# A change to a kernel

A Trainium2 kernel in Tile for eight cores. Each change is traced through the code before it is run; then its result is given, and at the end why.

## The inputs

From the reference program:

~~~python
D_MODEL = 2048
BATCH = 1
SEQ = 256
DEPTH = 1
CHUNK = 64
Q_BLOCK = 128
MLA_HEADS = 8
MLA_Q_LORA = 512
MLA_KV_LORA = 256
MLA_NOPE = 128
MLA_ROPE = 64
MLA_V = 128
ROPE_THETA = 10000.0
FOX_HEADS = 8
FOX_HEAD_DIM = 128
D_FF = 4 * D_MODEL
EPS = 1e-6
OFF_CQ = 0
OFF_CKV = OFF_CQ + MLA_Q_LORA
OFF_KR = OFF_CKV + MLA_KV_LORA
OFF_FQ = OFF_KR + MLA_ROPE
OFF_FK = OFF_FQ + FOX_HEADS * FOX_HEAD_DIM
OFF_FV = OFF_FK + FOX_HEADS * FOX_HEAD_DIM
OFF_FF = OFF_FV + FOX_HEADS * FOX_HEAD_DIM
OFF_G = OFF_FF + FOX_HEADS
D_IN = OFF_G + 2 * D_MODEL
kernel_name = "hybrid_mla_fox_gated_block"
_drawn_inputs = setup_float32
def setup_float32(seed: int = 0) -> dict:
    key = jax.random.key(0)
    ks = jax.random.split(key, 20)
    f32 = jnp.float32
    def w(k, shape, fan_in):
        return jax.random.normal(k, shape, f32) * (fan_in ** -0.5)
    def gain(k, shape):
        return 1.0 + 0.02 * jax.random.normal(k, shape, f32)
    return {
        "x": jax.random.normal(ks[0], (BATCH, SEQ, D_MODEL), f32),
        "attn_norm": gain(ks[1], (DEPTH, D_MODEL)),
        "w_in": w(ks[2], (DEPTH, D_MODEL, D_IN), D_MODEL),
        "fox_f_bias": jax.random.uniform(ks[3], (DEPTH, FOX_HEADS), f32, 1.0, 6.0),
        "q_norm": gain(ks[4], (DEPTH, MLA_Q_LORA)),
        "w_uq": w(ks[5], (DEPTH, MLA_Q_LORA, MLA_HEADS * (MLA_NOPE + MLA_ROPE)), MLA_Q_LORA),
        "kv_norm": gain(ks[6], (DEPTH, MLA_KV_LORA)),
        "w_ukv": w(ks[7], (DEPTH, MLA_KV_LORA, MLA_HEADS * (MLA_NOPE + MLA_V)), MLA_KV_LORA),
        "w_mla_branch": w(ks[8], (DEPTH, MLA_HEADS * MLA_V, D_MODEL), MLA_HEADS * MLA_V),
        "w_fox_branch": w(ks[9], (DEPTH, FOX_HEADS * FOX_HEAD_DIM, D_MODEL), FOX_HEADS * FOX_HEAD_DIM),
        "w_out": w(ks[10], (DEPTH, D_MODEL, D_MODEL), D_MODEL),
        "mlp_norm": gain(ks[11], (DEPTH, D_MODEL)),
        "w_up": w(ks[12], (DEPTH, D_MODEL, D_FF), D_MODEL),
        "w_down": w(ks[13], (DEPTH, D_FF, D_MODEL), D_FF),
        "final_norm": gain(ks[14], (D_MODEL,)),
    }
def setup_float32(seed=0):
    import zlib
    import numpy as np
    out = dict(_drawn_inputs(seed))
    spreads = {}
    factors = {'attn_norm': 8.0, 'q_norm': 8.0, 'kv_norm': 8.0, 'mlp_norm': 9.471, 'final_norm': 7.739}
    for name, (base, spread) in spreads.items():
        noise = np.random.default_rng([zlib.crc32(name.encode()), seed]).standard_normal(out[name].shape)
        drawn = base * np.exp(spread * noise) if base else spread * noise
        out[name] = __import__('jax').numpy.asarray(drawn.astype(out[name].dtype))
    for name, factor in factors.items():
        out[name] = (out[name] * factor).astype(out[name].dtype)
    return out
def setup_inputs():
    return {k: jnp.asarray(v).astype(jnp.bfloat16) for k, v in setup_float32(0).items()}
~~~

## The kernel

This version passes the check below.

~~~python
import math
import numpy as np
import concourse.bass as bass
from concourse import mybir
from concourse.replica_groups import get_cc_xor_peer_info
BF = mybir.dt.bfloat16
HF = mybir.dt.float16
F32 = mybir.dt.float32
AF = mybir.ActivationFunctionType
OP = mybir.AluOpType
AX = mybir.AxisListType
P = 128
D = 2048
EPS = 1e-6
NEG = -1.0e30
CORES = ("core_a", "core_b", "hbm")
GROUPS = [list(range(8))]
LOGSET = "natural_log_exp_and_others"
SIGSET = "sigmoid_and_others"
def input_shard_spec():
    c = CORES
    return {
        "fox_f_bias": (None, c),
        "w_uq": (None, None, c),
        "w_ukv": (None, None, c),
        "w_mla_branch": (None, None, c),
        "w_fox_branch": (None, None, c),
        "w_out": (None, None, c),
        "mlp_norm": (None, c),
        "w_up": (None, None, c),
        "w_down": (None, c, None),
    }
def rope_table():
    pos = np.arange(256, dtype=np.float32)
    inv = 1.0 / (10000.0 ** (np.arange(0, 64, 2, dtype=np.float32) / 64))
    ang = inv[:, None] * pos[None, :]
    cos, sin = np.cos(ang), np.sin(ang)
    t = np.stack([cos, sin, -sin], axis=1)
    return t
def kernel(tc, ins, outs):
    nc = tc.nc
    sync_dep = mybir.DependencyInfo(mybir.DependencyClass.Sync, mybir.DependencyReason.DATA)
    chain = []
    def wload(out, in_, depth=4):
        d = nc.sync.dma_start(out=out, in_=in_)
        chain.append(d)
        if len(chain) > depth:
            tc.add_manual_dep(d.ins, chain[-1 - depth].ins.name, sync_dep, reason="load window")
        return d
    rope = nc.inline_tensor(rope_table().astype(np.float16), name="rope_table")
    eye8 = nc.inline_tensor(np.eye(8, dtype=np.float32), name="eye8")
    out_v = outs[0].rearrange("b (t p) d -> p (b t) d", p=P)
    x_v = ins["x"].rearrange("b (t p) d -> p (b t) d", p=P)
    win = ins["w_in"].rearrange("l (k p) n -> p (l k) n", p=P)
    def kview(name):
        return ins[name].rearrange("l (k p) n -> p (l k) n", p=P)
    with (
        tc.sbuf_pool(name="sb", bufs=1) as sb,
        tc.psum_pool(name="pa", bufs=4) as pa,
        tc.psum_pool(name="pt", bufs=2) as pt,
        tc.psum_pool(name="pq", bufs=2) as pq,
    ):
        def S(name, shape, dt=BF, tag=None):
            return sb.tile(shape, dt, name=name, tag=tag or name)
        def acc():
            return pa.tile([P, 512], F32, name="acc")
        def small():
            return pq.tile([P, 512], F32, name="small")
        wsrc = S("wsrc", [P, 512])
        nc.vector.memset(wsrc[:], 0.0)
        ident = S("ident", [P, P])
        nc.gpsimd.memset(ident[:], 0.0)
        nc.gpsimd.affine_select(out=ident[:], in_=ident[:], compare_op=OP.not_equal, fill=1.0,
                                base=0, pattern=[[-1, P]], channel_multiplier=1)
        epst = S("epst", [P, 1], F32)
        nc.gpsimd.memset(epst[:], EPS)
        gsta = S("gsta", [16, P])
        nc.scalar.dma_start(out=gsta[:], in_=ins["attn_norm"].rearrange("l (k p) -> (l k) p", p=P))
        nc.scalar.preload_act_table_set(LOGSET)
        pid = nc.sync.partition_id()
        pidp = nc.gpsimd.partition_id()
        pidv = nc.vector.partition_id()
        pida = nc.scalar.partition_id()
        xt = [S(f"xt{t}", [P, D]) for t in range(2)]
        for t in range(2):
            for i in range(2):
                sl = slice(1024 * i, 1024 * i + 1024)
                nc.sync.dma_start(out=xt[t][:, sl], in_=x_v[:, t, sl])
        def wslice(name, off, tag, after=None):
            w = S(name, [P, 16, P], tag=tag)
            for i in range(4):
                d = wload(w[:, 4 * i : 4 * i + 4, :], win[:, 4 * i : 4 * i + 4, bass.ds(off, 128)])
                if after is not None and i == 0:
                    tc.add_manual_dep(d.ins, after.ins.name, sync_dep, reason="exchange first")
            return w
        cs = S("cs", [P, 3, 256], HF)
        nc.sync.dma_start(out=cs[0:32], in_=rope[:])
        wc = wslice("wc", pid * 128 + ((pid + 1) >> 3) * 3008, "L0")
        gstb = S("gstb", [32, P])
        nc.vector.memset(gstb[:], 0.0)
        wg = [[S(f"wg{b}{i}", [P, 8, 256], tag=f"L{4 + 2 * b + i}") for i in range(2)] for b in range(2)]
        def load_gate(b, i0, i1, depth=4):
            for i in range(i0, i1):
                wload(wg[b][i // 2][:, 4 * (i % 2) : 4 * (i % 2) + 4, :], win[:, 4 * i : 4 * i + 4, bass.ds(pid * 256 + 3912 + 2048 * b, 256)], depth)
        for i, (nm, r0, n) in enumerate((("q_norm", 0, 4), ("kv_norm", 4, 2), ("mlp_norm", 6, 2))):
            nc.sync.dma_start(out=gstb[r0 : r0 + n, :], in_=ins[nm].rearrange("l (k p) -> (l k) p", p=P))
            if i < 2:
                load_gate(0, i, i + 1, 6)
        wuq = S("wuq", [P, 4, 192])
        wload(wuq[:], kview("w_uq"))
        wukv = S("wukv", [P, 2, 256])
        wload(wukv[:], kview("w_ukv"))
        def pslice(w, off, cuts, after=None):
            for a, b in zip(cuts, cuts[1:]):
                d = wload(w[:, a:b, :], win[:, bass.ds(8 * (pid & 1) + a, b - a), bass.ds((pid >> 1) * 256 + off, 256)])
                if after is not None and a == cuts[0]:
                    tc.add_manual_dep(d.ins, after.ins.name, sync_dep, reason="exchange first")
        wk, wq, wv = [S(nm, [P, 8, 256], tag=f"L{i}") for i, nm in ((1, "wk"), (2, "wq"), (3, "wv"))]
        pslice(wk, 1856, (0, 2))
        ones = S("ones", [P, P])
        nc.gpsimd.memset(ones[:], 1.0)
        U = S("U", [P, P])
        nc.gpsimd.memset(U[:], 1.0)
        nc.gpsimd.affine_select(out=U[:], in_=U[:], compare_op=OP.is_ge, fill=0.0,
                                base=0, pattern=[[1, P]], channel_multiplier=-1)
        Um = S("Um", [P, P])
        nc.gpsimd.memset(Um[:], 0.0)
        nc.gpsimd.affine_select(out=Um[:], in_=Um[:], compare_op=OP.is_ge, fill=-1.0,
                                base=0, pattern=[[1, P]], channel_multiplier=-1)
        mfox = S("mfox", [P, P])
        nc.gpsimd.memset(mfox[:], 0.0)
        nc.gpsimd.affine_select(out=mfox[:], in_=mfox[:], compare_op=OP.is_ge, fill=NEG,
                                base=0, pattern=[[-1, P]], channel_multiplier=1)
        mmla = S("mmla", [P, P])
        nc.gpsimd.memset(mmla[:], 0.0)
        nc.gpsimd.memset(mmla[0:64, 64:128], NEG)
        xc = S("xc", [P, 2, 256])
        for t in range(2):
            nc.gpsimd.tensor_copy(xc[:, t, :], xt[t][:, bass.ds(pidp * 256, 256)])
        def rsqrt_mean(out, in_, n, tmp):
            nc.scalar.activation(tmp, in_, AF.Ln, scale=1.0 / n, bias=epst[0 : in_.shape[0], 0:1])
            nc.scalar.activation(out, tmp, AF.Exp, scale=-0.5)
        cqa = S("cqa", [P, 2, 8, P], HF)
        oma = S("oma", [P, 8, 256])
        ofa = S("ofa", [P, 8, 256])
        ma = [[S(f"ma{t}{j}", [P, 8, P]) for j in range(2)] for t in range(2)]
        ha = [[S(f"ha{t}{j}", [P, 8, P]) for j in range(2)] for t in range(2)]
        ssa = [S(f"ssa{t}", [P, 8, 1], F32) for t in range(2)]
        pieces = [[(0, 64), (512, 64), (1024, 64), (1536, 64)], [(0, 64), (512, 64), (1024, 64), (1536, 32), (1792, 32)]]
        da = [[S(f"da{t}{j}", [P, 8, f]) for j, (_, f) in enumerate(pieces[t])] for t in range(2)]
        h3w = [S(f"h3w{t}", [P, 4 - t, 8, 66]) for t in range(2)]
        h3l = S("h3l", [P, 2, 8, 34])
        h3a = [[h3w[0][:, j] for j in range(4)], [h3w[1][:, j] for j in range(3)] + [h3l[:, j] for j in range(2)]]
        pkq = S("pkq", [P, 3, 256], HF)
        fss = S("fss", [P, 4], F32)
        nc.gpsimd.memset(fss[:, 0:1], EPS)
        h3s = [[S(f"h3{t}{j}", [P, f + 2]) for j, (_, f) in enumerate(pieces[t])] for t in range(2)]
        for t in range(2):
            for j, (_, f) in enumerate(pieces[t]):
                nc.gpsimd.memset(h3s[t][j][:, f + 1 : f + 2], 0.0)
        early = [[cqa], [pkq], [oma], [ofa], ssa] + [[m] for m in ma[0] + ma[1] + ha[0] + ha[1]]
        late = [[d] for d in da[0] + da[1]] + [h3a[0], h3a[1][0:3], h3a[1][3:5]]
        nc.gpsimd.tensor_copy(cs[32:64, 0:2, :], cs[0:32, 0:3:2, :])
        nc.gpsimd.tensor_copy(cs[64:96, 0:2, :], cs[0:32, 0:3:2, :])
        nc.gpsimd.tensor_copy(cs[96:128, 0:2, :], cs[0:32, 0:2, :])
        E = mybir.EngineType
        with tc.manual_schedule(engines={E.PE, E.DVE, E.Activation, E.Pool, E.SP}):
            slot = {}
            def opened(groups):
                return tc.collective(replica_groups=GROUPS, shared_outs=[s[:] for grp in groups for s in grp], sems=len(groups))
            def send(dst, src, **pattern):
                return cc.remote_dma_broadcast_einops(dst[:], src[:], remote_sem=slot[id(dst)], **pattern)
            def gather(*pairs):
                inc = sum(send(dst, src, repeat="R p f -> S p R f") for dst, src in pairs)
                cc.wait_inc(slot[id(pairs[0][0])], inc, acquire=[dst[:] for dst, _ in pairs])
            def to_pair(dst, src):
                for arm in tc.SwitchCoreId([E.Pool], n=512):
                    peer = get_cc_xor_peer_info(arm.logical, 1, node_id_4=arm.node_id_4)
                    cc.remote_dma(dst[:], src[:], remote_sem=slot[id(dst)], pid=peer.peer_pid, routing_id=peer.peer_routing_id, dma_engine_mask=peer.peer_dma_mask)
                cc.wait_inc(slot[id(dst)], 16, acquire=[dst[:]])
            with opened(early) as cc:
                slot.update((id(s), sem) for grp, sem in zip(early, cc.sems) for s in grp)
                def warm(n, w=512):
                    ps = small()
                    for _ in range(n):
                        nc.tensor.matmul(ps[:, 0:w], wsrc[:, 0:P], wsrc[:, 0:w], start=True, stop=True)
                g = S("g", [P, 24], F32)
                warm(5)
                ps = pt.tile([P, 16], BF, name="tp")
                nc.tensor.transpose(ps[:], gsta[:], ident[0:16, 0:16])
                nc.vector.tensor_copy(g[:, 0:16], ps[:])
                warm(4)
                xT = S("xT", [P, 16, 256], HF, tag="W1")
                junk = S("junk", [P, 512])
                junk2 = S("junk2", [P, 512])
                dgx = [S(f"dgx{t}", [P, P], HF) for t in range(2)]
                xps = {}
                ss4 = [S(f"ss4{t}", [P, 4], F32) for t in range(2)]
                rx = [S(f"rx{t}", [P, 1], F32) for t in range(2)]
                rxt = [S(f"rxt{t}", [P, 1], F32) for t in range(2)]
                def x_square(t, h):
                    a = xt[t][:, 1024 * h : 1024 * h + 512]
                    b = xt[t][:, 1024 * h + 512 : 1024 * h + 1024]
                    nc.scalar.activation(junk[:], a, AF.Square, accum_out=ss4[t][:, 2 * h : 2 * h + 1])
                    nc.vector.scalar_tensor_tensor(out=junk2[:], in0=b, scalar=1.0, in1=b, op0=OP.mult, op1=OP.mult, accum_out=ss4[t][:, 2 * h + 1 : 2 * h + 2])
                def x_sum(t):
                    nc.vector.tensor_reduce(out=rx[t][:], in_=ss4[t][:], axis=AX.X, op=OP.add)
                def x_rsqrt(t):
                    rsqrt_mean(rx[t][:], rx[t][:], D, rxt[t][:])
                def x_diag(t):
                    if t:
                        nc.scalar.mul(dgx[t][:], ident[:], rx[t][:, 0:1])
                    else:
                        nc.vector.tensor_scalar(dgx[t][:], ident[:], rx[t][:, 0:1], None, op0=OP.mult)
                def x_transpose(t):
                    for q in range(4):
                        ps = acc() if t == 0 else small() if q < 2 else pt.tile([P, 512], F32, name="tp")
                        for k in range(4):
                            kk = 4 * q + k
                            nc.tensor.matmul(ps[:, k * P : k * P + P], xt[t][:, kk * P : kk * P + P], dgx[t][:], start=True, stop=True)
                        xps[t, q] = ps
                def x_evac(t, q, act):
                    dst = xT[:, 4 * q : 4 * q + 4, t * P : t * P + P]
                    src = xps[t, q][:].rearrange("p (k q) -> p k q", k=4)
                    if act:
                        for k in range(4):
                            nc.scalar.mul(dst[:, k, :], src[:, k, :], g[:, 4 * q + k : 4 * q + k + 1])
                    else:
                        nc.vector.tensor_tensor(dst, src, g[:, 4 * q : 4 * q + 4].unsqueeze(2).broadcast_to((P, 4, P)), op=OP.mult)
                x_square(0, 0)
                x_square(0, 1)
                x_sum(0)
                x_square(1, 0)
                x_rsqrt(0)
                x_square(1, 1)
                x_diag(0)
                x_sum(1)
                x_transpose(0)
                x_rsqrt(1)
                x_evac(0, 0, False)
                x_diag(1)
                x_evac(0, 1, True)
                warm(1)
                x_transpose(1)
                x_evac(0, 2, False)
                x_evac(0, 3, False)
                x_evac(1, 0, False)
                x_evac(1, 1, True)
                x_evac(1, 2, False)
                x_evac(1, 3, True)
                def gate(b, ps, k0=0, k1=16):
                    for i in range(round(2 * k0), round(2 * k1)):
                        k, j = i // 2, i % 2
                        nc.tensor.matmul(ps[:, j * 256 : j * 256 + 256], wg[b][k // 8][:, k % 8, j * P : j * P + P], xT[:, k, :],
                                         start=i == 0, stop=k == 15, skip_group_check=True)
                th = [S(f"th{b}", [P, 2, 2, P]) for b in range(2)]
                def gate_sigmoid(b, src):
                    nc.scalar.activation(th[b][:].rearrange("p t j q -> p j t q"), src[:].rearrange("p (j t q) -> p j t q", j=2, t=2), AF.Sigmoid)
                def proj_T(w):
                    ps = acc()
                    for k in range(16):
                        nc.tensor.matmul(ps[:, 0:256], w[:, k, :], xT[:, k, :], start=k == 0, stop=k == 15)
                    return ps
                inc = 0
                for t in range(2):
                    ps = acc()
                    for k in range(16):
                        nc.tensor.matmul(ps[:, 0:P], wc[:, k, :], xT[:, k, t * P : t * P + P], start=k == 0, stop=k == 15)
                    cqm = S(f"cqm{t}", [P, P], HF)
                    cqop = nc.vector.tensor_copy(cqm[:], ps[:, 0:P])
                    inc += cc.remote_dma_broadcast_einops(cqa[:, t], cqm[:], remote_sem=slot[id(cqa)], repeat="R p f -> S p R f")
                    if t == 0:
                        gT = S("gT", [P, 32])
                        for a in range(4):
                            nc.vector.transpose(gT[32 * a : 32 * a + 32, :], gstb[:, 32 * a : 32 * a + 32])
                        nc.vector.tensor_copy(g[:, 16:24], gT[:, 0:8])
                cc.wait_inc(slot[id(cqa)], inc, acquire=[cqa[:]])
                xTh = S("xTh", [P, 8, 256], HF, tag="xt1")
                nc.gpsimd.tensor_copy(xTh[:], xT[:, bass.ds(8 * (pidp & 1), 8), :])
                sel = S("sel", [8, 1], F32)
                nc.sync.dma_start(out=sel[:], in_=eye8[:, bass.ds(pid, 1)])
                wo = [S(f"wo{i}", [P, 8, 256]) for i in range(2)]
                pslice(wk, 1856, (2, 4, 8), cqop)
                fb = S("fb", [P, 1])
                nc.sync.dma_start(out=fb[:], in_=ins["fox_f_bias"].broadcast_to((P, 1)))
                pslice(wq, 832, (0, 4, 8))
                pslice(wv, 2880, (0, 4, 8))
                load_gate(0, 2, 4)
                load_gate(1, 0, 4)
                wbr = {}
                for nm in ("w_mla_branch", "w_fox_branch"):
                    wbr[nm] = S(nm, [P, 8, 256])
                    for i in range(2 if nm == "w_mla_branch" else 0):
                        wload(wbr[nm][:, 4 * i : 4 * i + 4, :], kview(nm)[:, 4 * i : 4 * i + 4, :])
                wup = [S(f"wup{i}", [P, 2, 1024]) for i in range(8)]
                def load_rest():
                    for i in range(2):
                        d = wload(wbr["w_fox_branch"][:, 4 * i : 4 * i + 4, :], kview("w_fox_branch")[:, 4 * i : 4 * i + 4, :])
                        if i == 0:
                            tc.add_manual_dep(d.ins, sendop.ins.name, sync_dep, reason="exchange first")
                    for i in range(3):
                        wload(wo[i // 2][:, 4 * (i % 2) : 4 * (i % 2) + 4, :], kview("w_out")[:, 4 * i : 4 * i + 4, :])
                def load_up(a, b, after=None):
                    for i in range(a, b):
                        d = wload(wup[i // 2][:, i % 2, :], kview("w_up")[:, i, :])
                        if after is not None and i == a:
                            tc.add_manual_dep(d.ins, after.ins.name, sync_dep, reason="exchange first")
                psg = [acc(), None]
                gate(0, psg[0], 0, 8)
                wuqs = S("wuqs", [P, 4, 256], HF)
                for k in range(4):
                    nc.vector.tensor_scalar(wuqs[:, k, 0:192], wuq[:, k, :], g[:, 16 + k : 17 + k], 1.0 / math.sqrt(192.0), op0=OP.mult, op1=OP.mult)
                nc.vector.tensor_copy(wuqs[:, :, 192:224], wuqs[:, :, 160:192])
                nc.vector.tensor_copy(wuqs[:, :, 224:256], wuqs[:, :, 128:160])
                wukvs = S("wukvs", [P, 2, 256], HF)
                for k in range(2):
                    nc.vector.tensor_scalar(wukvs[:, k, :], wukv[:, k, :], g[:, 20 + k : 21 + k], None, op0=OP.mult)
                class Head:
                    def __init__(self, name, v, oT, sc=None):
                        self.name, self.v, self.oT, self.sc = name, v, oT, sc
                        self.ps, self.p, self.rs, self.dg, self.pps, self.pT, self.ops = {}, {}, {}, {}, {}, {}, {}
                    def soft(self, t):
                        n, ps, nk = self.name, self.ps[t], P * (t + 1)
                        nmx = S(f"nmx{n}{t}", [P, 1], F32)
                        rs = S(f"rs{n}{t}", [P, 1], F32)
                        p = S(f"p{n}{t}", [P, 256])
                        nc.vector.reduce_max(out=nmx[:], in_=ps[:, 0:nk], axis=AX.X, negate=True)
                        if self.sc is not None:
                            sc = self.sc[t]
                            nc.vector.tensor_tensor(nmx[:], nmx[:], sc, op=OP.mult)
                            nc.scalar.activation(p[:, 0:nk], ps[:, 0:nk], AF.Exp, bias=nmx[:, 0:1], scale=sc, accum_out=rs[:])
                        else:
                            nc.scalar.activation(p[:, 0:nk], ps[:, 0:nk], AF.Exp, bias=nmx[:, 0:1], accum_out=rs[:])
                        self.p[t], self.rs[t] = p, rs
                    def diag(self, t):
                        n = self.name
                        ri = S(f"ri{n}{t}", [P, 1], F32)
                        nc.vector.reciprocal(ri[:], self.rs[t][:])
                        dg = S(f"dg{n}{t}", [P, P])
                        nc.vector.tensor_scalar(dg[:], ident[:], ri[:, 0:1], None, op0=OP.mult)
                        self.dg[t] = dg
                    def trans(self, t):
                        pps = pt.tile([P, 512], F32, name="tp")
                        for kb in range(t + 1):
                            nc.tensor.matmul(pps[:, kb * P : kb * P + P], self.p[t][:, kb * P : kb * P + P], self.dg[t][:], start=True, stop=True)
                        self.pps[t] = pps
                    def evac(self, t):
                        nk = P * (t + 1)
                        pT = S(f"pT{self.name}{t}", [P, 256])
                        nc.vector.tensor_copy(pT[:, 0:nk], self.pps[t][:, 0:nk])
                        self.pT[t] = pT
                    def pv(self):
                        ops = small()
                        for t in range(2):
                            for kb in range(t + 1):
                                nc.tensor.matmul(ops[:, t * P : t * P + P], self.v[:, kb, :], self.pT[t][:, kb * P : kb * P + P], start=kb == 0, stop=kb == t)
                        return nc.scalar.copy(self.oT[:], ops[:, 0:256])
                selh = S("selh", [8, 1], HF)
                nc.vector.tensor_copy(selh[:], sel[:])
                sqq = S("sqq", [P, 4, 256])
                sqk = S("sqk", [P, 2, 256])
                nc.vector.tensor_tensor(sqk[:].rearrange("p k (t q) -> p k t q", t=2), cqa[:, :, 4:6, :].rearrange("p t k q -> p k t q"), cqa[:, :, 4:6, :].rearrange("p t k q -> p k t q"), op=OP.mult)
                nc.scalar.activation(sqq[:, 0:3].rearrange("p k (t q) -> p k t q", t=2), cqa[:, :, 0:3, :].rearrange("p t k q -> p k t q"), AF.Square)
                kra = S("kra", [64, 256], F32)
                krb = S("krb", [64, 256], F32)
                def k_rope(out, rows, i, eng=nc.vector):
                    eng.tensor_tensor(out.rearrange("p (t q) -> p t q", t=2), cqa[rows, :, 6, :], cs[rows, i, :].rearrange("p (t q) -> p t q", t=2), op=OP.mult)
                k_rope(krb[0:32, :], slice(32, 64), 1)
                k_rope(krb[32:64, :], slice(0, 32), 1)
                k_rope(kra[:], slice(0, 64), 0, nc.gpsimd)
                nc.gpsimd.tensor_tensor(sqq[:, 3:4].rearrange("p k (t q) -> p k t q", t=2), cqa[:, :, 3:4, :].rearrange("p t k q -> p k t q"), cqa[:, :, 3:4, :].rearrange("p t k q -> p k t q"), op=OP.mult)
                psa = acc()
                for k in range(4):
                    nc.tensor.matmul(psa[:, 0:256], wuqs[:, k, 128:256], cqa[:, :, k, :], start=k == 0, stop=k == 3)
                psb = small()
                for k in range(2):
                    nc.tensor.matmul(psb[:, 0:256], ones[:], sqk[:, k, :], start=k == 0, stop=k == 1)
                rkvb = S("rkvb", [P, 256], F32)
                rkvt = S("rkvt", [P, 256], F32)
                nc.scalar.activation(rkvt[:], psb[:, 0:256], AF.Ln, scale=1.0 / 256, bias=epst[:, 0:1])
                psk = small()
                for k in range(2):
                    nc.tensor.matmul(psk[:, 0:256], wukvs[:, k, 0:128], cqa[:, :, 4 + k, :], start=k == 0, stop=k == 1)
                psq = acc()
                for k in range(4):
                    nc.tensor.matmul(psq[:, 0:256], wuqs[:, k, 0:128], cqa[:, :, k, :], start=k == 0, stop=k == 3)
                krT = S("krT", [P, 256], HF)
                nc.vector.tensor_tensor(krT[0:64, :], kra[:], krb[:], op=OP.add)
                nc.scalar.copy(krT[64:128, :], krT[0:64, :])
                nc.scalar.activation(rkvb[:], rkvt[:], AF.Exp, scale=-0.5)
                qab = S("qab", [P, 256], HF)
                for i in range(2):
                    hp = slice(64 * i, 64 * i + 64)
                    nc.vector.tensor_tensor(qab[hp, :], psa[hp, 0:256], cs[hp, i, :], op=OP.mult)
                knT = S("knT", [P, 256], HF)
                nc.vector.tensor_tensor(knT[:], psk[:, 0:256], rkvb[:], op=OP.mult)
                qnT = S("qnT", [P, 256], HF)
                nc.scalar.copy(qnT[:], psq[:, 0:256])
                mv = S("mv", [P, 2, P])
                psv = small()
                for t in range(2):
                    for k in range(2):
                        nc.tensor.matmul(psv[:, t * P : t * P + P], cqa[:, t, 4 + k, :], wukvs[:, k, 128:256], start=k == 0, stop=k == 1)
                pc = pt.tile([P, 512], F32, name="tp")
                for t in range(2):
                    for k in range(2):
                        nc.tensor.matmul(pc[:, t : t + 1], sqk[:, k, t * P : t * P + P], ones[:, 0:1], start=k == 0, stop=k == 1)
                for t in range(2):
                    for k in range(4):
                        nc.tensor.matmul(pc[:, 2 + t : 3 + t], sqq[:, k, t * P : t * P + P], ones[:, 0:1], start=k == 0, stop=k == 3)
                fps = pt.tile([P, 512], F32, name="tp")
                for t in range(2):
                    nc.tensor.matmul(fps[:, t : t + 1], cqa[0:8, t, 7, :], selh[:], start=True, stop=True)
                def proj_pair(w, ps, i0=0, i1=16):
                    for h in range(2):
                        for k in range(max(i0 - 8 * h, 0), min(i1 - 8 * h, 8)):
                            nc.tensor.matmul(ps[:, h * 256 : h * 256 + 256], w[:, k, h * P : h * P + P], xTh[:, k, :], start=k == 0, stop=k == 7)
                psfk = acc()
                proj_pair(wk, psfk, 0, 4)
                rc = S("rc", [P, 4], F32)
                rct = S("rct", [P, 4], F32)
                nc.scalar.activation(rct[:, 0:2], pc[:, 0:2], AF.Ln, scale=1.0 / 256, bias=epst[:, 0:1])
                nc.scalar.activation(rct[:, 2:4], pc[:, 2:4], AF.Ln, scale=1.0 / 512, bias=epst[:, 0:1])
                nc.scalar.activation(rc[:], rct[:], AF.Exp, scale=-0.5)
                fbf = S("fbf", [P, 1], F32)
                nc.vector.tensor_copy(fbf[:], fb[:])
                z = S("z", [P, 2], F32)
                nc.vector.tensor_scalar(z[:], fps[:, 0:2], fbf[:, 0:1], None, op0=OP.add)
                za = S("za", [P, 2], F32)
                nc.vector.scalar_tensor_tensor(out=za[:], in0=z[:], scalar=-1.0, in1=z[:], op0=OP.mult, op1=OP.min)
                ze = S("ze", [P, 2], F32)
                nc.scalar.activation(ze[:], za[:], AF.Exp)
                nc.scalar.activation(ze[:], ze[:], AF.Ln, bias=1.0)
                sp = S("sp", [P, 2], F32)
                nc.vector.tensor_scalar(sp[:], z[:], -1.0, 0.0, op0=OP.mult, op1=OP.max)
                for t in range(2):
                    nc.scalar.mul(mv[:, t, :], psv[:, t * P : t * P + P], rc[:, t : t + 1])
                omT = S("omT", [P, 256])
                M = Head("m", mv, omT, [rc[:, 2 + t : 3 + t] for t in range(2)])
                for t in range(2):
                    nk = P * (t + 1)
                    ps = acc()
                    nc.tensor.matmul(ps[:, 0:nk], qab[:, t * P : t * P + P], krT[:, 0:nk], start=True, stop=False)
                    nc.tensor.matmul(ps[:, t * P + 64 : nk], ident[:], mmla[:, 64:128], start=False, stop=False)
                    M.ps[t] = ps
                for t in range(2):
                    nk = P * (t + 1)
                    nc.tensor.matmul(M.ps[t][:, 0:nk], qnT[:, t * P : t * P + P], knT[:, 0:nk], start=False, stop=True)
                M.soft(0)
                M.soft(1)
                M.diag(0)
                M.diag(1)
                nc.vector.tensor_tensor(sp[:], sp[:], ze[:], op=OP.add)
                lf = S("lf", [P, 2, P], HF)
                for t in range(2):
                    nc.vector.tensor_scalar(lf[:, t, :], ones[:], sp[:, t : t + 1], None, op0=OP.mult)
                xcT = S("xcT", [P, 2, 2, P], tag="krb")
                xcTg = S("xcTg", [P, 2, 2, P], F32, tag="sqq")
                xc4 = xc[:].rearrange("p t (j c) -> p t j c", j=2)
                def xc_transpose(a0, a1):
                    for a in range(a0, a1):
                        for b in range(4):
                            nc.vector.transpose(xcT[32 * a : 32 * a + 32, :, :, 32 * b : 32 * b + 32].rearrange("p j t q -> p t j q"), xc4[32 * b : 32 * b + 32, :, :, 32 * a : 32 * a + 32])
                xc_transpose(0, 3)
                own_v = bass.ds((pidv & 1) * 256, 256)
                peer_a = bass.ds((1 - (pida & 1)) * 256, 256)
                skq = S("skq", [P, 3, 256], HF)
                qs = 1.0 / math.sqrt(128.0)
                proj_pair(wk, psfk, 4)
                nc.scalar.copy(skq[:, 0, :], psfk[:, peer_a])
                psfq = acc()
                proj_pair(wq, psfq)
                nc.scalar.mul(skq[:, 1, :], psfq[:, peer_a], qs)
                psv = small()
                for t in range(2):
                    for k in range(8):
                        nc.tensor.matmul(psv[:, t * 256 : t * 256 + 256], xTh[:, k, t * P : t * P + P], wv[:, k, :], start=k == 0, stop=k == 7)
                psv3 = psv[:].rearrange("p (t d) -> p t d", t=2)
                sendop = nc.scalar.copy(skq[:, 2, :].rearrange("p (t d) -> p t d", t=2), psv3[:, :, bass.ds((1 - (pida & 1)) * P, P)])
                to_pair(pkq, skq)
                load_rest()
                M.trans(0)
                M.evac(0)
                M.trans(1)
                M.evac(1)
                gate(0, psg[0], 8, 13)
                M.pv()
                gather((oma, omT))
                gate(0, psg[0], 13, 16)
                psg[1] = acc()
                gate(1, psg[1], 0, 1)
                fkT = S("fkT", [P, 256], HF)
                nc.vector.tensor_tensor(fkT[:], psfk[:, own_v], pkq[:, 0, :], op=OP.add)
                fqT = S("fqT", [P, 256], HF)
                nc.vector.scalar_tensor_tensor(out=fqT[:], in0=psfq[:, own_v], scalar=qs, in1=pkq[:, 1, :], op0=OP.mult, op1=OP.add)
                fv = S("fv", [P, 2, P])
                nc.vector.tensor_tensor(fv[:], psv3[:, :, bass.ds((pidv & 1) * P, P)], pkq[:, 2, :].rearrange("p (t d) -> p t d", t=2), op=OP.add)
                ofT = S("ofT", [P, 256])
                F = Head("f", fv, ofT)
                for t in range(2):
                    nk = P * (t + 1)
                    ps = acc()
                    nc.tensor.matmul(ps[:, 0:nk], fqT[:, t * P : t * P + P], fkT[:, 0:nk], start=True, stop=False)
                    if t:
                        nc.tensor.matmul(ps[:, 0:P], lf[:, 0, :], Um[:], start=False, stop=False)
                    nc.tensor.matmul(ps[:, t * P : nk], lf[:, t, :], U[:], start=False, stop=False)
                    nc.tensor.matmul(ps[:, t * P : nk], ident[:], mfox[:], start=False, stop=True)
                    F.ps[t] = ps
                F.soft(0)
                F.soft(1)
                nc.scalar.preload_act_table_set(SIGSET)
                F.diag(0)
                F.diag(1)
                gate(1, psg[1], 1, 7)
                F.trans(0)
                F.evac(0)
                F.trans(1)
                F.evac(1)
                xc_transpose(3, 4)
                for j in range(2):
                    nc.vector.tensor_scalar(xcTg[:, j], xcT[:, j], g[:, 22 + j : 23 + j], None, op0=OP.mult)
                gate(1, psg[1], 7, 9.5)
                ofop = F.pv()
                gather((ofa, ofT))
                d = wload(wo[1][:, 4:8, :], kview("w_out")[:, 12:16, :])
                tc.add_manual_dep(d.ins, ofop.ins.name, sync_dep, reason="exchange first")
                load_up(0, 2)
                gate(1, psg[1], 9.5, 16)
                gate_sigmoid(0, psg[0])
                gate_sigmoid(1, psg[1])
                nc.scalar.preload_act_table_set(LOGSET)
                m2 = [[S(f"m2{t}{j}", [P, P]) for j in range(2)] for t in range(2)]
                mop = []
                def branch(b, t, j):
                    nm, oall = (("w_mla_branch", oma), ("w_fox_branch", ofa))[b]
                    ps = acc()
                    for hd in range(8):
                        nc.tensor.matmul(ps[:, 0:P], wbr[nm][:, hd, j * P : j * P + P], oall[:, hd, t * P : t * P + P], start=hd == 0, stop=hd == 7)
                    tmp = S(f"tmp{t}{j}{b}", [P, P])
                    nc.vector.tensor_tensor(tmp[:], ps[:, 0:P], th[b][:, t, j, :], op=OP.mult)
                    return tmp
                for t in range(2):
                    a = [branch(0, t, j) for j in range(2)]
                    for j in range(2):
                        b = branch(1, t, j)
                        mop.append(nc.vector.tensor_tensor(m2[t][j][:], a[j][:], b[:], op=OP.add))
                        gather((ma[t][j], m2[t][j]))
                    load_up(2 + t, 3 + t, mop[-1])
                hT = S("hT", [P, 4, P])
                hg = [[S(f"hg{t}{j}", [P, P]) for j in range(2)] for t in range(2)]
                hsq = [S(f"hsq{t}", [P, 256]) for t in range(2)]
                pso = []
                for t in range(2):
                    pso.append(acc())
                for t in range(2):
                    ps = pso[t]
                    for kj in range(2):
                        for j in range(2):
                            for c in range(8):
                                k = 2 * c + kj
                                nc.tensor.matmul(ps[:, j * P : j * P + P], wo[k // 8][:, k % 8, j * P : j * P + P], ma[t][kj][:, c, :],
                                                 start=k == 0 and j == 0, stop=kj == 1 and c == 7, skip_group_check=True)
                    for j in range(2):
                        hop = nc.vector.scalar_tensor_tensor(out=hg[t][j][:], in0=ps[:, j * P : j * P + P], scalar=g[:, 22 + j : 23 + j], in1=xcTg[:, j, t, :], op0=OP.mult, op1=OP.add)
                        gather((ha[t][j], hg[t][j]))
                    if t:
                        load_up(4, 16, hop)
                    nc.vector.tensor_tensor(hT[:, 2 * t : 2 * t + 2, :], ps[:, 0:256].rearrange("p (j q) -> p j q", j=2), xcT[:, :, t, :], op=OP.add)
                    nc.scalar.activation(hsq[t][:], hT[:, 2 * t : 2 * t + 2, :].rearrange("p j q -> p (j q)"), AF.Square)
                own = S("own", [P, 8], F32)
                nc.sync.dma_start(out=own[:], in_=eye8[bass.ds(pid, 1), :].broadcast_to((P, 8)))
                gown = [S(f"gown{i}", [P, n, f], tag=("wuq", "wukv")[i]) for i, (n, f) in enumerate(((4, 64), (2, 32)))]
                for i, (n, f) in enumerate(((4, 64), (2, 32))):
                    src = ins["final_norm"].rearrange("(o n c f) -> o n c f", o=1, n=2048 // (8 * f), c=8)
                    nc.sync.dma_start(out=gown[i][:].unsqueeze(2), in_=src[:, 2048 // (8 * f) - n :, bass.ds(pid, 1), :].broadcast_to((P, n, 1, f)))
                wdn = [[S(f"wdn{j}{i}", [P, 4, 512], tag=f"L{2 * j + i}") for i in range(2)] for j in range(4)]
                for j in range(4):
                    for i in range(4):
                        wload(wdn[j][i // 2][:, 2 * (i % 2) : 2 * (i % 2) + 2, :], kview("w_down")[:, 2 * i : 2 * i + 2, 512 * j : 512 * j + 512])
                uT = [S(f"uT{t}", [P, 8, P]) for t in range(2)]
                pss = [[acc(), acc()] for t in range(2)]
                def up(t, *ks):
                    for k in ks:
                        for j in range(8):
                            nc.tensor.matmul(pss[t][j // 4][:, (j % 4) * P : (j % 4) * P + P], wup[k // 2][:, k % 2, j * P : j * P + P], ha[t][k % 2][:, k // 2, :],
                                             start=k == 0 and j % 4 == 0, stop=k == 15, skip_group_check=True)
                def up_evac(t):
                    for i in range(2):
                        rl = S(f"rl{t}{i}", [P, 512], tag=("krl", "sqq", "rkvb", "rkvt")[2 * t + i])
                        nc.scalar.activation(rl[:], pss[t][i][:], AF.Relu)
                        nc.vector.tensor_tensor(uT[t][:, 4 * i : 4 * i + 4, :].rearrange("p a b -> p (a b)"), rl[:], pss[t][i][:], op=OP.mult)
                up(0, 0, 2, 1, 3)
                up(1, 0, 2, 1, 3)
                pc = small()
                ssm = [S(f"ssm{v}", [P, 1], F32) for v in range(2)]
                for v in range(2):
                    for j in range(2):
                        nc.tensor.matmul(pc[:, v : v + 1], hsq[v][:, j * P : j * P + P], ones[:, 0:1], start=j == 0, stop=j == 1)
                for v in range(2):
                    nc.vector.tensor_copy(ssm[v][:], pc[:, v : v + 1])
                gather(*zip(ssa, ssm))
            with opened(late) as cc:
                slot.update((id(s), sem) for grp, sem in zip(late, cc.sems) for s in grp)
                htk = S("htk", [P, 512], tag="sqk")
                for a in range(4):
                    for b in range(4):
                        nc.vector.transpose(htk[32 * b : 32 * b + 32, :].rearrange("p (v c) -> p v c", v=4)[:, :, 32 * a : 32 * a + 32], hT[32 * a : 32 * a + 32, :, 32 * b : 32 * b + 32])
                hsel = [S(f"hsel{t}", [P, 8, 256]) for t in range(2)]
                for t in range(2):
                    for c in range(8):
                        nc.vector.tensor_scalar(hsel[t][:, c, :], htk[:, 256 * t : 256 * t + 256], own[:, c : c + 1], None, op0=OP.mult)
                for k in range(4, 12):
                    up(0, k)
                    up(1, k)
                up(0, *range(12, 16))
                up_evac(0)
                up(1, *range(12, 16))
                up_evac(1)
                r2 = S("r2", [P, 2], F32)
                for t in range(2):
                    nc.vector.tensor_reduce(out=r2[:, t : t + 1], in_=ssa[t][:].rearrange("p r o -> p (r o)"), axis=AX.X, op=OP.add)
                nc.vector.tensor_scalar(r2[:], r2[:], 1.0 / D, EPS, op0=OP.mult, op1=OP.add)
                nc.vector.reciprocal(r2[:], r2[:])
                hss = S("hss", [P, 2, 5], F32)
                Of = S("Of", [P, 2, D], tag="W1")
                def down(t, j):
                    c0, f = pieces[t][j]
                    n = 8 * f
                    part = S(f"part{t}{j}", [P, 8, f])
                    ps = acc()
                    for k in range(8):
                        nc.tensor.matmul(ps[:, 0:n], uT[t][:, k, :], wdn[c0 // 512][k // 4][:, k % 4, c0 % 512 : c0 % 512 + n], start=k == 0, stop=k == 7)
                    nc.vector.scalar_tensor_tensor(out=part[:].rearrange("p s f -> p (s f)"), in0=ps[:, 0:n], scalar=r2[:, t : t + 1],
                                                   in1=hsel[t][:].rearrange("p s c -> p (s c)")[:, c0 : c0 + n], op0=OP.mult, op1=OP.add)
                    dst = da[t][j]
                    inc = send(dst, part, rearrange="R P S F -> S P R F")
                    cc.wait_inc(slot[id(dst)], inc, acquire=[dst[:]])
                def total(t, j):
                    f = pieces[t][j][1]
                    if t and j in (2, 3):
                        ps = small()
                        for c in range(8):
                            nc.tensor.matmul(ps[:, 0:f], ident[:], da[t][j][:, c, :], start=c == 0, stop=c == 7)
                        return ps[:, 0:f]
                    hf = S(f"hf{t}{j}", [P, f], F32, tag=f"hf{j}")
                    nc.vector.tensor_reduce(out=hf[:], in_=da[t][j][:].rearrange("p c f -> p f c"), axis=AX.X, op=OP.add)
                    return hf[:]
                def reduce(t, j):
                    hf = total(t, j)
                    c0, f = pieces[t][j]
                    h3 = h3s[t][j]
                    gn = gown[0][:, c0 // 512, :] if f == 64 else gown[1][:, c0 // 256 - 6, :]
                    with nc.allow_low_precision(reason="one rounding of a partial sum of squares"):
                        if (t, j) == (1, 4):
                            nc.vector.scalar_tensor_tensor(out=junk2[:, 0:f], in0=hf, scalar=1.0 / D, in1=hf, op0=OP.mult, op1=OP.mult, accum_out=h3[:, f : f + 1])
                        else:
                            nc.scalar.activation(junk[:, 0:f], hf, AF.Square, scale=1.0 / math.sqrt(D), accum_out=h3[:, f : f + 1])
                    nc.vector.tensor_tensor(h3[:, 0:f], hf, gn, op=OP.mult)
                    incs[t].append(send(h3a[t][j], h3, repeat="R p f -> S p R f"))
                incs = [[], []]
                def arrived(t, a, b):
                    cc.wait_inc(slot[id(h3a[t][a])], sum(incs[t][a:b]), acquire=[h[:] for h in h3a[t][a:b]])
                def meansq(dst, src, f):
                    nc.vector.tensor_reduce(out=dst, in_=src[:, :, :, f : f + 1].rearrange("p a s o -> p (a s o)"), axis=AX.X, op=OP.add)
                pre = S("pre", [P, 1], F32)
                rf = [S(f"rf{t}", [P, 1], F32) for t in range(2)]
                def rnorm(t, bias):
                    rft = S(f"rft{t}", [P, 1], F32)
                    nc.scalar.activation(rft[:], fss[:, 2 + t : 3 + t], AF.Ln, bias=bias)
                    nc.scalar.activation(rf[t][:], rft[:], AF.Exp, scale=-0.5)
                def store(t, j, act):
                    c0, f = pieces[t][j]
                    dst = Of[:, t, c0 : c0 + 8 * f].rearrange("p (s f) -> p s f", s=8)
                    src = h3a[t][j][:, :, 0:f]
                    if act:
                        nc.scalar.mul(dst, src, rf[t][:, 0:1])
                    else:
                        nc.vector.tensor_scalar(dst, src, rf[t][:, 0:1], None, op0=OP.mult)
                    nc.sync.dma_start(out=out_v[:, t, c0 : c0 + 512], in_=Of[:, t, c0 : c0 + 512])
                down(0, 0)
                down(0, 1)
                reduce(0, 0)
                down(1, 0)
                reduce(0, 1)
                down(0, 2)
                reduce(1, 0)
                down(0, 3)
                reduce(0, 2)
                down(1, 1)
                reduce(0, 3)
                down(1, 2)
                reduce(1, 1)
                arrived(0, 0, 4)
                meansq(fss[:, 2:3], h3w[0], 64)
                rnorm(0, epst[:, 0:1])
                down(1, 3)
                down(1, 4)
                reduce(1, 2)
                store(0, 0, True)
                reduce(1, 3)
                reduce(1, 4)
                arrived(1, 0, 3)
                store(0, 1, False)
                meansq(fss[:, 1:2], h3w[1], 64)
                nc.vector.tensor_reduce(out=pre[:], in_=fss[:, 0:2], axis=AX.X, op=OP.add)
                store(0, 2, False)
                arrived(1, 3, 5)
                meansq(fss[:, 3:4], h3l, 32)
                store(0, 3, False)
                rnorm(1, pre[:, 0:1])
                def scale(j, act):
                    c0, f = pieces[1][j]
                    dst = Of[:, 1, c0 : c0 + 8 * f].rearrange("p (s f) -> p s f", s=8)
                    if act:
                        nc.scalar.mul(dst, h3a[1][j][:, :, 0:f], rf[1][:, 0:1])
                    else:
                        nc.vector.tensor_scalar(dst, h3a[1][j][:, :, 0:f], rf[1][:, 0:1], None, op0=OP.mult)
                scale(3, True)
                for j in (0, 4, 1, 2):
                    scale(j, False)
                for j in (0, 3, 1, 2):
                    c0 = 512 * j
                    (nc.scalar if j == 3 else nc.sync).dma_start(out=out_v[:, 1, c0 : c0 + 512], in_=Of[:, 1, c0 : c0 + 512])
~~~

## The check

Each version is built for the chip and then run in the instruction-level simulator with its race detector on. The run must end, and the outputs must be finite and agree with the reference within bounds. A version can fail by a data race, a semaphore race, a deadlock, NaN or inf, wrong values, a read of memory that it has not written, or a refusal by the build. The simulator fills memory that was never written with NaN and refuses most reads of bytes that still belong to an earlier tile. Tile gives a tile its slot at its first write; tiles of one tag take their slots in the order in which the code first writes them, while other ready work may be reordered; a deadlock over slots is found when the kernel is built. The race detector takes semaphore waits and drains, with what follows from them, as order. Queue order serves between TensorE's matmuls and transposes, except in the row-tile case below; on another engine it does not order a compute instruction's write after an earlier compute instruction's read, whatever the distance. It also counts as data races, when nothing orders them, two engines on one PSUM bank and 32-partition quadrant, reads included; two matmuls from different row tiles of one tiling mode into one bank and quadrant; and two Pool instructions in which different Q7 cores both read or both write the same 16 partitions, the cores being counted from each operand's start partition. A wait on an engine's compute instruction covers its earlier compute instructions. Most reads of SBUF or PSUM bytes last written under another tensor's name are refused, padding included.

## Change 1, to the kernel above

~~~diff
--- before.py
+++ after.py
@@ -637,24 +637,22 @@
                     cc.wait_inc(slot[id(dst)], inc, acquire=[dst[:]])
                 def total(t, j):
                     f = pieces[t][j][1]
-                    if t and j in (2, 3):
-                        ps = small()
-                        for c in range(8):
-                            nc.tensor.matmul(ps[:, 0:f], ident[:], da[t][j][:, c, :], start=c == 0, stop=c == 7)
-                        return ps[:, 0:f]
+                    if t and j > 1:
+                        sums = [small()] if j == 2 else [small(), acc()]
+                        for ps in sums:
+                            for c in range(8):
+                                nc.tensor.matmul(ps[:, 0:f], ident[:], da[t][j][:, c, :], start=c == 0, stop=c == 7)
+                        return sums[0][:, 0:f], sums[-1][:, 0:f]
                     hf = S(f"hf{t}{j}", [P, f], F32, tag=f"hf{j}")
                     nc.vector.tensor_reduce(out=hf[:], in_=da[t][j][:].rearrange("p c f -> p f c"), axis=AX.X, op=OP.add)
-                    return hf[:]
+                    return hf[:], hf[:]
                 def reduce(t, j):
-                    hf = total(t, j)
+                    hfa, hf = total(t, j)
                     c0, f = pieces[t][j]
                     h3 = h3s[t][j]
                     gn = gown[0][:, c0 // 512, :] if f == 64 else gown[1][:, c0 // 256 - 6, :]
                     with nc.allow_low_precision(reason="one rounding of a partial sum of squares"):
-                        if (t, j) == (1, 4):
-                            nc.vector.scalar_tensor_tensor(out=junk2[:, 0:f], in0=hf, scalar=1.0 / D, in1=hf, op0=OP.mult, op1=OP.mult, accum_out=h3[:, f : f + 1])
-                        else:
-                            nc.scalar.activation(junk[:, 0:f], hf, AF.Square, scale=1.0 / math.sqrt(D), accum_out=h3[:, f : f + 1])
+                        nc.scalar.activation(junk[:, 0:f], hfa, AF.Square, scale=1.0 / math.sqrt(D), accum_out=h3[:, f : f + 1])
                     nc.vector.tensor_tensor(h3[:, 0:f], hf, gn, op=OP.mult)
                     incs[t].append(send(h3a[t][j], h3, repeat="R p f -> S p R f"))
                 incs = [[], []]
@@ -668,15 +666,15 @@
                     rft = S(f"rft{t}", [P, 1], F32)
                     nc.scalar.activation(rft[:], fss[:, 2 + t : 3 + t], AF.Ln, bias=bias)
                     nc.scalar.activation(rf[t][:], rft[:], AF.Exp, scale=-0.5)
-                def store(t, j, act):
+                def scale(t, j, act):
                     c0, f = pieces[t][j]
                     dst = Of[:, t, c0 : c0 + 8 * f].rearrange("p (s f) -> p s f", s=8)
-                    src = h3a[t][j][:, :, 0:f]
                     if act:
-                        nc.scalar.mul(dst, src, rf[t][:, 0:1])
+                        nc.scalar.mul(dst, h3a[t][j][:, :, 0:f], rf[t][:, 0:1])
                     else:
-                        nc.vector.tensor_scalar(dst, src, rf[t][:, 0:1], None, op0=OP.mult)
-                    nc.sync.dma_start(out=out_v[:, t, c0 : c0 + 512], in_=Of[:, t, c0 : c0 + 512])
+                        nc.vector.tensor_scalar(dst, h3a[t][j][:, :, 0:f], rf[t][:, 0:1], None, op0=OP.mult)
+                def store(t, j, eng=nc.sync):
+                    eng.dma_start(out=out_v[:, t, 512 * j : 512 * j + 512], in_=Of[:, t, 512 * j : 512 * j + 512])
                 down(0, 0)
                 down(0, 1)
                 reduce(0, 0)
@@ -696,28 +694,24 @@
                 down(1, 3)
                 down(1, 4)
                 reduce(1, 2)
-                store(0, 0, True)
+                scale(0, 0, True)
                 reduce(1, 3)
                 reduce(1, 4)
                 arrived(1, 0, 3)
-                store(0, 1, False)
+                scale(0, 1, False)
+                store(0, 1)
+                store(0, 0)
                 meansq(fss[:, 1:2], h3w[1], 64)
                 nc.vector.tensor_reduce(out=pre[:], in_=fss[:, 0:2], axis=AX.X, op=OP.add)
-                store(0, 2, False)
+                scale(0, 2, False)
+                store(0, 2)
                 arrived(1, 3, 5)
                 meansq(fss[:, 3:4], h3l, 32)
-                store(0, 3, False)
+                scale(0, 3, False)
+                store(0, 3)
                 rnorm(1, pre[:, 0:1])
-                def scale(j, act):
-                    c0, f = pieces[1][j]
-                    dst = Of[:, 1, c0 : c0 + 8 * f].rearrange("p (s f) -> p s f", s=8)
-                    if act:
-                        nc.scalar.mul(dst, h3a[1][j][:, :, 0:f], rf[1][:, 0:1])
-                    else:
-                        nc.vector.tensor_scalar(dst, h3a[1][j][:, :, 0:f], rf[1][:, 0:1], None, op0=OP.mult)
-                scale(3, True)
+                scale(1, 3, True)
                 for j in (0, 4, 1, 2):
-                    scale(j, False)
+                    scale(1, j, False)
                 for j in (0, 3, 1, 2):
-                    c0 = 512 * j
-                    (nc.scalar if j == 3 else nc.sync).dma_start(out=out_v[:, 1, c0 : c0 + 512], in_=Of[:, 1, c0 : c0 + 512])
+                    store(1, j, nc.scalar if j == 3 else nc.sync)
~~~

### Trace

1. The diff, hunk by hunk.
 - `total`: for t=1 with j in 2, 3, 4 it sums `da[t][j]` on TensorE. j=2 uses one `small()` bank. j=3 and 4 use a `small()` and an `acc()`, each with its own eight matmuls. It now returns a pair. Touched: pools `pq` (2 slots) and `pa` (4 slots), and tag `hf4` disappears.
 - `reduce`: ScalarE squares `hfa`, VectorE multiplies `hf`. The special (1,4) VectorE square into `junk2` is gone.
 - `store` is split into `scale(t, j, act)` and `store(t, j, eng)`, on `Of`, `rf`, `h3a`, `out_v`.
 - Tail: `scale(0,0,True)` no longer stores at once; `store(0,1)` then `store(0,0)` follow `scale(0,1,False)`. The local `scale(j, act)` and the direct DMA calls become `scale(1, j, ...)` and `store(1, j, ...)`.

2. Values returned by `total`. For j=2, `sums = [small()]`, so `sums[0]` and `sums[-1]` are the same tile. For j=3, `sums` has two different tiles with f=64 and f=32 columns (`pieces[1][3]` is (1536, 32), so f=32 for both j=3 and j=4). For j=2, f=64. For t=0 and for t=1 with j below 2, `hf[:], hf[:]` is returned and unpacked by `hfa, hf = total(t, j)`. The phrase "f=64" for j=3 above is wrong: f is 32 in both the j=3 and j=4 calls. Every caller of `total` is `reduce`, so no caller gets a bare pair.

3. Are the new matmuls well formed? `nc.tensor.matmul(ps[:, 0:f], ident[:], da[t][j][:, c, :], start=c == 0, stop=c == 7)` with j=4: stationary 128x128 bf16, moving 128x32 bf16, output 128x32 fp32, 128 bytes per partition inside one 2 KiB bank. c=0 starts, c=3 adds, c=7 stops. The result is the identity times the sum over eight senders, which is what the removed `tensor_reduce` over `p f c` gave. The groups run one after another: eight into `small`, then eight into `acc`. The two tiles hold different banks, so the start of the second cannot clear the bits of the first. Both sums are complete and equal.

4. Is `da[1][4]` filled before TensorE reads it? `down(1, 4)` sends `part14` and then runs `cc.wait_inc(slot[id(dst)], inc, acquire=[dst[:]])`. `reduce(1, 4)` comes later in the code. The acquire names the whole tile `da[1][4]`, so the dependence is on the tile, whichever engine reads it. Both matmul groups read [P,8,32] within its extent. Closed by that acquire.

5. PSUM slots: can an extra `acc()` stall for ever? First writes of `acc` in the late section, in order: down(0,0), (0,1), (1,0), (0,2), (0,3), (1,1), (1,2), (1,3), (1,4), then the two new ones in reduce(1,3) and reduce(1,4). The four slots before the first new tile are those of down(1,1), (1,2), (1,3), (1,4). The first new tile needs down(1,1)'s slot, freed by its `scalar_tensor_tensor` on VectorE, which is issued before. The second needs down(1,2)'s slot, freed likewise.
 The earlier four `pss` tiles are freed by `up_evac`, which precedes all of them.

6. `small` slots: `pc` of the first section, then reduce(1,2), (1,3), (1,4). The tile of (1,3) needs the slot of `pc`, whose readers are the `ssm` copies. The tile of (1,4) needs the slot of (1,2), whose readers are the ScalarE Square and the VectorE multiply in `reduce(1, 2)`. Both stand earlier on their queues than anything in reduce(1,4). Does either reader wait on a later instruction? The Square writes `junk` and one column of `h3`; the multiply reads `gn`, loaded long before. Neither does. Every wait points backwards in the written order, so no cycle appears on one core.

7. Bank conflict question. For j=2 ScalarE and VectorE both read one `small` bank. The Trainium skill's PSUM page says that two engines on one bank and quadrant collide even when both only read. Tile's bank tracking serialises same-bank accesses of two engines within a tensor, and there is a single tensor here, so the multiply waits for the Square. For j=3 and 4 ScalarE reads `small` and VectorE reads `acc`: distinct live tiles, distinct banks. While ScalarE reads `small`, TensorE writes `acc`, again another bank. Reuse of either bank follows the release of all its readers. Closed.

8. Operand rules. The multiply has `hf` in PSUM and `gn` in SBUF, so only one tensor input from PSUM. For j=4 `gn` is `gown[1][:, 1792 // 256 - 6, :]` = index 1, shape [P,32], matching `hf`. The Square reads PSUM fp32 and writes bf16 `junk[:, 0:32]` in SBUF, with `accum_out=h3[:, 32:33]` in a [P,34] tile; byte offset 64 is aligned to bf16. The call remains inside `allow_low_precision`.

9. `h3` for (1,4): column 33 is zeroed by the Pool memset at setup, column 32 by ScalarE, columns 0 to 31 by VectorE. The `send` after them reads all 34, so all bytes have writers. The two engines write disjoint columns. `junk` is only written here, all by ScalarE through tracked tile accesses. The arithmetic is the same: (hf/sqrt(2048)) squared and summed equals hf*hf/2048 summed, up to rounding. Square is already used between the Ln and Exp activations under the same table choice.

10. Semaphores. `incs[1].append(...)` still happens once for each of five pieces, and `arrived(1, 3, 5)` sums entries 3 and 4, appended by reduce(1,3) and reduce(1,4) before it. `slot` keys are unchanged. No wait was removed.

11. Stores. `scale(0, 0, True)` uses `rf[0]`, after `rnorm(0, ...)`. `store(0, 0)` reads `Of[:, 0, 0:512]`, written by that scale. `store(0, 1)` reads 512 to 1023, written just before. Then pieces 2 and 3 follow. All four t=0 blocks are stored once, and for t=0 c0 equals 512*j.
 For t=1, `scale(1, 3, True)` writes 1536 to 1791 on ScalarE, and the loop writes pieces 0, 4, 1, 2; piece 4 covers 1792 to 2047. `store(1, 3, nc.scalar)` reads 1536 to 2047 after both. `rnorm(1, ...)` precedes all five. Does the new `def scale` leave a missing name or a bad argument? `scale(1, j, False)` matches the three-parameter form, and the old definition is removed.

12. `Of` shares tag `W1` with `xT`. Its first write is still `scale(0, 0, True)`, long after the last `xT` reader in `gate(1, psg[1], 9.5, 16)`. Moving the DMA later touches no slot.

13. Weighing: no step left an open fault. The riskiest access is the extra `acc()` group in reduce(1,3) and reduce(1,4), with its paired reads; it closes because `small` and `acc` are separate banks and the reused slots are released by earlier VectorE instructions of `down`. The forecast is a pass.

Verdict before the run: it passes the check (chance of passing: 91 in 100).

### Result

The version passed the check.

## Why change 1 passed

A near version was refused by the build:

~~~text
AssertionError: scalar_tensor_tensor: in0 and in1 cannot both be in PSUM; an instruction reads at most one non-scalar input from PSUM (copy one to SBUF first)
~~~

From that version to this one:

~~~diff
--- before.py
+++ after.py
@@ -639,21 +639,19 @@
                     f = pieces[t][j][1]
                     if t and j > 1:
-                        ps = small()
-                        for c in range(8):
-                            nc.tensor.matmul(ps[:, 0:f], ident[:], da[t][j][:, c, :], start=c == 0, stop=c == 7)
-                        return ps[:, 0:f]
+                        sums = [small()] if j == 2 else [small(), acc()]
+                        for ps in sums:
+                            for c in range(8):
+                                nc.tensor.matmul(ps[:, 0:f], ident[:], da[t][j][:, c, :], start=c == 0, stop=c == 7)
+                        return sums[0][:, 0:f], sums[-1][:, 0:f]
                     hf = S(f"hf{t}{j}", [P, f], F32, tag=f"hf{j}")
                     nc.vector.tensor_reduce(out=hf[:], in_=da[t][j][:].rearrange("p c f -> p f c"), axis=AX.X, op=OP.add)
-                    return hf[:]
+                    return hf[:], hf[:]
                 def reduce(t, j):
-                    hf = total(t, j)
+                    hfa, hf = total(t, j)
                     c0, f = pieces[t][j]
                     h3 = h3s[t][j]
                     gn = gown[0][:, c0 // 512, :] if f == 64 else gown[1][:, c0 // 256 - 6, :]
                     with nc.allow_low_precision(reason="one rounding of a partial sum of squares"):
-                        if t and j > 2:
-                            nc.vector.scalar_tensor_tensor(out=junk2[:, 0:f], in0=hf, scalar=1.0 / D, in1=hf, op0=OP.mult, op1=OP.mult, accum_out=h3[:, f : f + 1])
-                        else:
-                            nc.scalar.activation(junk[:, 0:f], hf, AF.Square, scale=1.0 / math.sqrt(D), accum_out=h3[:, f : f + 1])
+                        nc.scalar.activation(junk[:, 0:f], hfa, AF.Square, scale=1.0 / math.sqrt(D), accum_out=h3[:, f : f + 1])
                     nc.vector.tensor_tensor(h3[:, 0:f], hf, gn, op=OP.mult)
                     incs[t].append(send(h3a[t][j], h3, repeat="R p f -> S p R f"))
~~~

The easiest place to break was the sum of squares for pieces (1,3) and (1,4), once their totals sit in PSUM. The near version kept `nc.vector.scalar_tensor_tensor(... in0=hf, scalar=1.0 / D, in1=hf ...)` under `if t and j > 2:`, while `total` returned `ps[:, 0:f]`. Both tensor inputs were therefore in PSUM, and the message refuses exactly that: "in0 and in1 cannot both be in PSUM". The rule comes from the message. The Trainium skill's PSUM page agrees, and adds that the chip would read the second input as zeros without an error.

This version squares with `nc.scalar.activation(junk[:, 0:f], hfa, AF.Square, ...)`, which has one tensor input. The remaining VectorE multiply pairs `hf` in PSUM with `gn` in SBUF. In the kernel before the change the (1,4) form was legal because `hf` was then the SBUF tile `S(f"hf{t}{j}", ...)`.

ScalarE and VectorE both read a PSUM total for (1,2), (1,3) and (1,4); before the change they already did so for (1,2) and (1,3). For j=3 and 4, `[small(), acc()]` gives them separate tiles and so separate banks. For j=2 they share one tile, and Tile orders the two reads. The pools hold 4 + 2 + 2 = 8 banks before and after; the `acc` slots taken again are those of `down(1, 1)` and `down(1, 2)`, both read earlier.

The trace in hindsight. The forecast was right. Step 8 decided it: one PSUM tensor input in the multiply, and a Square with a single input; step 7 closed the bank question.

Step 9 says "`junk` is only written here": `x_square` writes it too, also from ScalarE.

Step 13 says "the reused slots are released by earlier VectorE instructions of `down`". That holds for the two `acc` slots. The `small` slots are released by the `ssm` copies and, for (1,4), by the ScalarE Square and the VectorE multiply of `reduce(1, 2)`, as step 6 has it.

Step 2 corrected its own f=64. The pass settles the slot-cycle doubts of steps 5 and 6 for the build, and the bank doubt of step 7 in the simulator.

To carry over. When a sum moves from an SBUF tile into PSUM, check every later instruction that takes it twice: a VectorE instruction may read at most one tensor input from PSUM. Check also whether two engines then read the same bank.
